# Two-layer transformer trunk with top-256 sparse attention and squared-ReLU MLPs

A Trainium2 kernel in Tile, and a series of changes to it. Each change is traced through the code, then its result is given.

The kernel keeps activations feature-major in SBUF and splits the fp32 operands of its GEMMs and attention products into a high and a low part, so that TensorE sums several products per tile in PSUM. In the first layer, index scores go to `sc`, `threshold` finds the 256th largest score bit by bit, and `mask` turns the scores into an additive bias. Attention then runs in units of one 128-token block and four heads: `unit` writes probabilities into `pj` buffers, and `pv_stream` transposes and multiplies them `LAG` = 2 units later. Python generators joined by `weave` fix the order in which instructions are issued. Dependencies on tiles and the generated semaphores order the engines from that issue order.

## The inputs

The reference program's inputs, by name, type and shape:

~~~text
x: float32 [1, 1024, 1024]
meta_tokens: float32 [16, 1024]
attn_norm: float32 [2, 1024]
mlp_norm: float32 [2, 1024]
mlp_w1: float32 [2, 1024, 4096]
mlp_w2: float32 [2, 4096, 1024]
a_w_in: float32 [1, 1024, 2120]
a_q_gain: float32 [1, 64]
a_k_gain: float32 [1, 64]
a_w_out: float32 [1, 1024, 1024]
kv_norm: float32 [1024]
kv_w: float32 [1024, 2064]
kv_f_bias: float32 [16]
kv_k_gain: float32 [64]
b_w_q: float32 [1, 1024, 1024]
b_q_gain: float32 [1, 64]
b_w_out: float32 [1, 1024, 1024]
~~~

## The kernel

This version passes the check below. Parts that the changes do not touch are left out, as marked.

~~~python
import math
from contextlib import ExitStack
from itertools import islice
import concourse.bass as bass
import concourse.tile as tile
from concourse import mybir
from concourse.masks import make_identity
from concourse._compat import with_exitstack
F32 = mybir.dt.float32
F32R = mybir.dt.float32r
I32 = mybir.dt.int32
AF = mybir.ActivationFunctionType
OP = mybir.AluOpType
PSUM = bass.MemoryType.PSUM
P = 128
D = 1024
NK = D // P
SEQ = 1024
NMETA = 16
T = SEQ + NMETA
NB = SEQ // P
NW = NB + 1
HD = 64
AH = 16
AG = 4
IH = 8
FF = 4096
TOPK = 256
EPS = 1e-6
NEG = -1.0e30
FAR = -3.0e38
BIG = 2.0 ** 100
QW, KW = 1024, 256
CH_A = ((0, 348), (348, 346), (694, 346))
CH_Q = ((NMETA, 342), (NMETA + 342, 342), (NMETA + 684, 340))
CH_B = ((NMETA, 512), (NMETA + 512, 512))
CH_V = ((0, NMETA + 256), (NMETA + 256, 256), (NMETA + 512, 256), (NMETA + 768, 256))
SQW = 348
LOOKB = 2
PACE = 1.0
LAGB = (6, 3)
FILLS = (5, 10, 7, 8)
BPB = (2, 2, 1, 1, 2, 2, 1, 1)
L = [NMETA + P * (b + 1) for b in range(NB)]
SC_OFF = {}
_o = 0
for _b in range(1, NB):
    SC_OFF[_b] = _o
    _o += L[_b]
SC_W = _o
WIN = [(0, NMETA)] + [(NMETA + P * b, P) for b in range(NB)]
ACT_SET = (2, 3, 5, 6)
LAG = 2
def chunks_of(n):
    parts = -(-n // 512)
    size = -(-n // parts)
    size += size % 2
    out, s = [], 0
    while s < n:
        out.append((s, min(size, n - s)))
        s += size
    return out
@with_exitstack
def trunk(ctx: ExitStack, tc: tile.TileContext, x, meta_tokens, attn_norm, mlp_norm, mlp_w1, mlp_w2,
# ... lines 65 to 70 left out
    cst = ctx.enter_context(tc.tile_pool(name="cst", bufs=1))
    ps = ctx.enter_context(tc.tile_pool(name="ps", bufs=1, space=PSUM))
    wp = ctx.enter_context(tc.tile_pool(name="wp", bufs=2))
    big = ctx.enter_context(tc.tile_pool(name="big", bufs=1))
    n_ps = [0]
    def bank(tag="ps"):
        n_ps[0] += 1
        return ps.tile([P, 512], F32, tag=tag, name=f"ps{n_ps[0]}", bufs={"ps": 4, "pt": 3, "po": 1}[tag])
    nc.scalar.preload_act_table_set("natural_log_exp_and_others")
    ident = cst.tile([P, P], F32, name="ident")
    make_identity(nc, ident)
    sel = cst.tile([P, P], F32, name="sel")
# ... lines 83 to 85 left out
    sel2 = cst.tile([P, 2], F32, name="sel2")
# ... lines 87 to 89 left out
    ones = cst.tile([P, P], F32, name="ones")
    nc.vector.memset(ones, 1.0 / D)
    eps = cst.tile([P, 1], F32, name="eps")
    nc.vector.memset(eps, EPS)
    gains = cst.tile([P, 6], F32, name="gains")
# ... lines 95 to 97 left out
    G_AQ, G_AK, G_BK, G_BQ = (gains[:, i:i + 1] for i in range(4))
    ng = cst.tile([P, 4, NK], F32, name="ng")
    for i, g in enumerate((mlp_norm[0], mlp_norm[1], kv_norm, attn_norm[1])):
        nc.sync.dma_start(ng[:, i, :], g.rearrange("(k p) -> p k", p=P), allow_slow_non_contiguous=True)
    def copy(dst, src, scale=1.0):
        nc.scalar.activation(dst, src, AF.Copy, scale=scale)
    def f32(ap):
        return ap.bitcast(F32)
    def split(hi, lo, src, pool=False):
        copy(hi, src)
        (nc.gpsimd if pool else nc.vector).tensor_tensor(lo, src, f32(hi), OP.subtract)
    n_w = [0]
    def w_tiles():
        n_w[0] += 1
        i = n_w[0]
        return (wp.tile([P, NK, P], F32, tag="wr", name=f"wr{i}"), wp.tile([P, NK, P], F32R, tag="wh", name=f"wh{i}"),
                wp.tile([P, NK, P], F32R, tag="wl", name=f"wl{i}"))
    def weights(w, c0, n, r0=0, gain=None, pool=False):
        raw, wh, wl = w_tiles()
        nc.sync.dma_start(raw[:, :, 0:n], w[r0:r0 + D, c0:c0 + n].rearrange("(k p) m -> p k m", p=P))
        if gain is not None:
            nc.gpsimd.tensor_tensor(raw[:, :, 0:n], raw[:, :, 0:n],
                                    gain.rearrange("p (k o) -> p k o", o=1).to_broadcast([P, NK, n]), OP.mult)
        split(wh[:, :, 0:n], wl[:, :, 0:n], raw[:, :, 0:n], pool)
        return wh, wl
    def wide_weights(w, c0, gain=None):
# ... lines 124 to 133 left out
        return out_
    def gemm(w, c0, n, xh, xl, chunks, evac, r0=0, gain=None, pool=False):
        wh, wl = weights(w, c0, n, r0, gain, pool)
        outs = [bank("pt" if n_w[0] % 2 else "ps") for _ in chunks]
        for k in range(NK):
            for j, (a, b) in enumerate(((wh, xh), (wh, xl), (wl, xh))):
                for o, (s, m) in zip(outs, chunks):
                    nc.tensor.matmul(o[0:n, 0:m], a[:, k, 0:n], b[:, k, s:s + m],
                                     start=(k == 0 and j == 0), stop=(k == NK - 1 and j == 2))
            if k == NK - 1:
                evac([(o, s, m) for o, (s, m) in zip(outs, chunks)])
            yield
    def gemm_c(w, c0, n, xh, xl, chunks, evac, gain=None, pool=False, fine=False):
        wh, wl = weights(w, c0, n, 0, gain, pool)
        post = None
# ... lines 149 to 165 left out
    def gemm_v(w, c0, xh, xl, evac, gain=None):
        ws = wide_weights(w, c0, gain)
        for t, (t0, n) in enumerate(WIN):
# ... lines 169 to 176 left out
            yield
    def weave(*gs):
        live = [[g[0], g[1], 0, g[2] if len(g) > 2 else 1.0] for g in gs]
        while live:
            x = min(live, key=lambda q: (q[2] + 0.5) / q[1] * q[3])
            if next(x[0], "end") == "end":
                live.remove(x)
            x[2] += 1
    def run(g):
        for _ in g:
            pass
    def pump(g, n):
        for _ in range(n):
            if next(g, "end") == "end":
                return False
        return True
    def chain(*gs):
        for g in gs:
            yield from g
    def alternate(a, b):
        live = True
        while live:
            live = False
            for g in (a, b):
                if next(g, "end") != "end":
                    live = True
                    yield
    def merge(a, na, b, nb):
        live = True
        while live:
            live = pump(a, na) | pump(b, nb)
    def newton(y, v, y2):
        nc.vector.scalar_tensor_tensor(y2, v, -0.5 * EPS, y2, OP.add, OP.mult)
        nc.vector.scalar_tensor_tensor(y, y2, 1.5, y, OP.add, OP.mult)
    def rsqrt_small(v, y, y2):
        nc.scalar.activation(y2, v, AF.Ln)
        nc.scalar.activation(y, y2, AF.Exp, scale=-0.5)
        nc.vector.tensor_tensor(y2, y, y, OP.mult)
        nc.vector.tensor_tensor(y2, y2, v, OP.mult)
        nc.vector.tensor_scalar(y2, y2, -0.5, 1.5, OP.mult, OP.add)
        nc.vector.tensor_tensor(y, y, y2, OP.mult)
    n_hn = [0]
    HW_ = 348
    def head_norm(hp, o, s, m, gain, dst, sqt, nb, ee=None):
        n_hn[0] += 1
        i = n_hn[0]
        src = o[:, 0:m]
        sq = sqt[:, 0:m]
        nc.scalar.activation(sq, src, AF.Square)
        return lambda: head_norm_rest(hp, i, src, sq, s, m, gain, dst, nb, ee)
    def head_norm_rest(hp, i, src, sq, s, m, gain, dst, nb, ee):
# ... lines 228 to 230 left out
        ln = hp.tile([P, HW_], F32, tag="ln", name=f"ln{i}", bufs=1)[:, 0:m]
        y = hp.tile([P, HW_], F32, tag="y", name=f"y{i}", bufs=1)[:, 0:m]
# ... lines 233 to 247 left out
    FULL = [P, NK, T]
    s3 = big.tile([P, IH, T], F32R, tag="A", name="qis")
    scb = big.tile(FULL, F32, tag="B", name="sc")
# ... lines 251 to 257 left out
    def scs(b):
        return sc[:, SC_OFF[b]:SC_OFF[b] + L[b]]
    att_in = tc.alloc_tile_pool(name="att_in", bufs=1, reuse_waits="tile")
    tri = att_in.tile([P, P], F32, name="tri")
# ... lines 262 to 264 left out
    va = att_in.tile([P, NW, AG, P], F32R, name="va")
    ka = att_in.tile([P, AG // 2, T], F32, name="ka")
    s8 = att_in.tile([P, 3, NW * AH], F32, name="s8")
    xp = tc.alloc_tile_pool(name="xp", bufs=1)
    xh = xp.tile(FULL, F32R, name="xh")
    xl = xp.tile(FULL, F32R, name="xl")
    def x_rows(t):
        return meta_tokens if t == 0 else x[P * (t - 1):P * t, :]
    with tc.tile_pool(name="p0", bufs=6) as p0:
        gB = p0.tile([P, D], F32, name="gB", bufs=1)
        for t, (t0, n) in enumerate(WIN):
            xt = p0.tile([P, D], F32, tag="xt", name=f"xt{t}")
# ... lines 277 to 279 left out
            sq = p0.tile([P, D], F32, tag="xsq", name=f"xsq{t}", bufs=1)
            st = p0.tile([P, 4], F32, tag="st", name=f"st{t}")
# ... lines 282 to 289 left out
            for c in range(2):
                pt = bank().rearrange("p (j q) -> p j q", j=4)
                for j in range(4):
                    k = 4 * c + j
                    nc.tensor.transpose(pt[:, j, 0:n], xt[0:n, k * P:(k + 1) * P], ident[0:n, 0:n])
                split(xh[:, 4 * c:4 * c + 4, t0:t0 + n], xl[:, 4 * c:4 * c + 4, t0:t0 + n], pt[:, :, 0:n])
    w_in = a_w_in[0]
    with tc.tile_pool(name="inw", bufs=2, reuse_waits="tile") as iw:
        rc = iw.tile([P, T], F32, name="rc", bufs=1)
        rs = iw.tile([P, T], F32, name="rs", bufs=1)
        nc.sync.dma_start(rc, rope_cos)
        nc.sync.dma_start(rs, rope_sin)
        def rope(src, dst, rows, name):
            rot = iw.tile([P, T], F32, tag="rot", name=f"rot{name}", bufs=1)
            for q in range(0, rows, 32):
                o = q ^ 32
                nc.sync.dma_start(rot[q:q + 32], src[o:o + 32])
            nc.gpsimd.tensor_tensor(rot[0:rows], rot[0:rows], rs[0:rows], OP.mult)
            nc.gpsimd.tensor_tensor(src[0:rows], src[0:rows], rc[0:rows], OP.mult)
            nc.vector.tensor_tensor(dst, src[0:rows], rot[0:rows], OP.add)
        trifar = iw.tile([P, P], F32, name="trifar", bufs=1)
        nc.vector.memset(trifar, 0.0)
        nc.gpsimd.affine_select(out=trifar, in_=trifar, pattern=[[-1, P]], compare_op=OP.is_ge, fill=FAR,
                                base=0, channel_multiplier=1)
        kih = iw.tile([P, T], F32R, name="kih", bufs=1)
        kil = iw.tile([P, T], F32R, name="kil", bufs=1)
        wsg = iw.tile([P, NB, IH], F32, name="wsg", bufs=1)
        wab = iw.tile([P, NB, IH], F32, name="wab", bufs=1)
        raws = {}
        def raw_tile(name, s):
            if s == 0:
                raws[name] = iw.tile([P, T], F32, tag="raw", name=f"raw_{name}")
            return raws[name]
        def ends(s):
            return s == CH_A[-1][0]
        def ki_evac(o, s, m):
# ... lines 326 to 328 left out
            if not ends(s):
                return
            rope(raw, raw[0:HD], HD, "ki")
            split(kih[0:HD], kil[0:HD], raw[0:HD])
            nc.sync.dma_start(f32(kih[HD:P]), f32(kih[0:HD]))
            nc.sync.dma_start(f32(kil[HD:P]), f32(kil[0:HD]))
            wt = bank()
            for b in range(1, NB):
                t0 = NMETA + P * b
                nc.tensor.transpose(wt[:, b * IH:b * IH + IH], wi[:, t0:t0 + P], ident[0:IH, 0:IH])
            wv = wt[:, IH:NB * IH].rearrange("p (b h) -> p b h", h=IH)
            nc.vector.tensor_scalar(wsg[:, 1:], wv, 0.0, 2.0, OP.is_ge, OP.mult)
            nc.vector.tensor_scalar(wsg[:, 1:], wsg[:, 1:], -1.0, None, OP.add)
            nc.vector.scalar_tensor_tensor(wab[:, 1:], wv, IH ** -0.5 * HD ** -0.5, wsg[:, 1:], OP.mult, OP.mult)
        def qi_evac(mi):
            def evac(o, s, m):
                raw = raw_tile(f"qi{mi}", s)
                copy(raw[:, s:s + m], o[:, 0:m])
                if not ends(s):
                    return
                rope(raw, raw, P, f"qi{mi}")
                e, o = 2 * mi, 2 * mi + 1
                copy(s3[0:HD, e], raw[0:HD])
                copy(s3[HD:P, o], raw[HD:P])
                nc.vector.tensor_tensor(s3[HD:P, e], raw[0:HD], f32(s3[0:HD, e]), OP.subtract)
                nc.vector.tensor_tensor(s3[0:HD, o], raw[HD:P], f32(s3[HD:P, o]), OP.subtract)
            return evac
        def k_evac(mi):
            def evac(o, s, m):
                raw = raw_tile(f"k{mi}", s)
                rest = head_norm(iw, o, s, m, G_AK, raw, sqa[:, s:], 1)
                def post():
                    rest()
                    if ends(s):
                        rope(raw, ka[:, mi], P, f"k{mi}")
                return post
            return evac
        def v_evac(t, n, o):
            split(va[0:n, t, :, 0:HD], va[0:n, t, :, HD:P], o[0:n, 0:KW].rearrange("p (g d) -> p g d", d=HD))
        rqb, qas = [], []
        def q_evac(mi):
            def evac(o, s, m):
                raw = raw_tile(f"q{mi}", s)
                nc.scalar.activation(sqa[:, s:s + m], o[:, 0:m], AF.Square)
                copy(raw[:, s:s + m], o[:, 0:m], G_AQ)
                if not ends(s):
                    return
                for t, (t0, n) in enumerate(WIN):
                    nc.tensor.matmul(rqb[0][:, t * AH + 2 * mi:t * AH + 2 * mi + 2], sqa[:, t0:t0 + P], sel2,
                                     start=True, stop=True)
                if mi == 0:
                    qas.append(big.tile(FULL, F32, tag="A", name="qa"))
                rope(raw, qas[0][:, mi], P, f"q{mi}")
            return evac
        def scores(b):
            sb = scs(b)
            t0 = NMETA + P * b
            for h in range(IH):
                for s, m in chunks_of(L[b]):
                    o = bank()
                    nc.tensor.matmul(o[:, 0:m], s3[:, h, t0:t0 + P], kih[:, s:s + m], start=True, stop=False)
                    nc.tensor.matmul(o[:, 0:m], s3[:, h, t0:t0 + P], kil[:, s:s + m], start=False, stop=True)
                    tm = iw.tile([P, 456], F32, tag="tm", name=f"tm{b}_{h}_{s}", bufs=2)
                    nc.scalar.activation(tm[:, 0:m], o[:, 0:m], AF.Relu, scale=wab[:, b, h:h + 1])
                    if h == 0:
                        nc.vector.tensor_scalar(sb[:, s:s + m], tm[:, 0:m], wsg[:, b, h:h + 1], None, OP.mult)
                    else:
                        nc.vector.scalar_tensor_tensor(sb[:, s:s + m], tm[:, 0:m], wsg[:, b, h:h + 1],
                                                       sb[:, s:s + m], OP.mult, OP.add)
                if h % 2:
                    yield
            nc.vector.tensor_tensor(sb[:, L[b] - P:], sb[:, L[b] - P:], trifar, OP.add)
        cand = iw.tile([P, 2, NB], I32, name="cand", bufs=1)
        flip = iw.tile([P, NB], I32, name="flip", bufs=1)
        cnt = iw.tile([P, 2, NB], F32, name="cnt", bufs=1)
        dlt = iw.tile([P, NB], I32, name="dlt", bufs=1)
        one = iw.tile([P, NB], I32, name="one", bufs=1)
        lim = iw.tile([P, NB], F32, name="lim", bufs=1)
        for b in range(1, NB):
            nc.vector.memset(lim[:, b:b + 1], float(L[b] - 2 * TOPK + 1 if b in ACT_SET else L[b] - TOPK))
        def count(b, dst, th, op):
            nc.vector.tensor_scalar(eqb[:, 0:L[b]], scs(b), th, None, op, OP.add, accum_out=dst[:, b:b + 1])
        def threshold(b0, b1):
            bs = slice(b0, b1)
            on_act = [b for b in range(b0, b1) if b in ACT_SET]
            on_dve = [b for b in range(b0, b1) if b not in ACT_SET]
            for b in range(b0, b1):
                count(b, cnt[:, 0], 0.0, OP.is_ge)
            nc.vector.tensor_scalar(dlt[:, bs], cnt[:, 0, bs], float(TOPK), -1.0, OP.is_lt, OP.mult)
            nc.vector.tensor_scalar(cand[:, 0, bs], dlt[:, bs], 1 << 30, None, OP.bitwise_xor)
            nc.vector.tensor_scalar(one[:, bs], dlt[:, bs], 2.0, 1.0, OP.mult, OP.add)
            yield
            cur = 0
            for bit in range(30, -1, -1):
                nxt = (1 << (bit - 1)) if bit else 0
                cf = cand[:, cur].bitcast(F32)
                for b in on_act:
                    nc.scalar.activation(ajunk[:, 0:L[b]], scs(b), AF.Sign, bias=cf[:, b:b + 1], scale=-1.0,
                                         accum_out=cnt[:, cur, b:b + 1])
                nc.vector.tensor_scalar(flip[:, bs], cand[:, cur, bs], nxt, None, OP.bitwise_xor)
                for b in on_dve:
                    count(b, cnt[:, cur], cf[:, b:b + 1], OP.is_lt)
                nc.vector.tensor_tensor(dlt[:, bs], cnt[:, cur, bs], lim[:, bs], OP.is_gt)
                nc.vector.scalar_tensor_tensor(cand[:, 1 - cur, bs], dlt[:, bs], bit, flip[:, bs],
                                               OP.logical_shift_left, OP.bitwise_xor)
                cur = 1 - cur
                yield
            up = cand[:, 1 - cur]
            nc.vector.tensor_tensor(up[:, bs], cand[:, cur, bs], one[:, bs], OP.add)
            for b in range(b0, b1):
                count(b, cnt[:, 0], up.bitcast(F32)[:, b:b + 1], OP.is_ge)
            nc.vector.tensor_scalar(dlt[:, bs], cnt[:, 0, bs], float(TOPK), None, OP.is_ge)
            nc.vector.tensor_tensor(one[:, bs], one[:, bs], dlt[:, bs], OP.mult)
            nc.vector.tensor_tensor(cand[:, cur, bs], cand[:, cur, bs], one[:, bs], OP.add)
            th = cand[:, cur].bitcast(F32)
            yield
            for b in range(b0, b1):
                mask(b, th)
                yield
        def mask(b, th):
            sb = scs(b)
            n = L[b]
            t = th[:, b:b + 1]
            count(b, cnt[:, 0], t, OP.is_gt)
            nc.vector.tensor_scalar(eqb[:, 0:n], sb, t, None, OP.is_equal)
            nc.vector.tensor_tensor_scan(rank[:, 0:n], eqb[:, 0:n], eqb[:, 0:n], 0.0, OP.add, OP.max)
            nc.vector.tensor_scalar(cnt[:, 1, b:b + 1], cnt[:, 0, b:b + 1], -1.0, float(TOPK), OP.mult, OP.add)
            nc.vector.scalar_tensor_tensor(eqb[:, 0:n], rank[:, 0:n], cnt[:, 1, b:b + 1], eqb[:, 0:n],
                                           OP.is_le, OP.mult)
            nc.vector.scalar_tensor_tensor(rank[:, 0:n], sb, t, eqb[:, 0:n], OP.is_gt, OP.add)
            nc.gpsimd.tensor_scalar(sb, rank[:, 0:n], -NEG, NEG, OP.mult, OP.add)
            nc.gpsimd.tensor_tensor(sb[:, n - P:], sb[:, n - P:], tri, OP.add)
        def a_gemm(c0, n, evac):
            return gemm_c(w_in, c0, n, xh, xl, CH_A, evac, pool=True)
        run(a_gemm(QW + 2 * KW + 512, HD + IH, ki_evac))
        for mi in range(IH // 2):
            run(a_gemm(QW + 2 * KW + mi * P, P, qi_evac(mi)))
        run(chain(*[a_gemm(QW + mi * P, P, k_evac(mi)) for mi in range(2)]))
        weave((chain(*[scores(b) for b in range(1, 5)]), 16), (gemm_v(w_in, QW + KW, xh, xl, v_evac), 9))
        rqb.append(bank())
        thr = threshold(1, 5)
        weave((chain(*[scores(b) for b in range(5, NB)]), 12),
              (chain(*[a_gemm(mi * P, P, q_evac(mi)) for mi in range(2)]), 6), (thr, 37))
        if "sc" in dbg:
            nc.sync.dma_start(dbg["sc"], sc[:, 0:SC_W])
        weave((threshold(5, NB), 36), (chain(*[a_gemm(mi * P, P, q_evac(mi)) for mi in range(2, QW // P)]), 18))
        qa = qas[0]
        rv, ry, ry2 = (s8[:, i] for i in range(3))
        nc.vector.tensor_scalar(rv, rqb[0][:, 0:NW * AH], EPS, None, OP.add)
        rsqrt_small(rv, ry, ry2)
        nc.vector.tensor_scalar(rv, ry, HD ** -0.5, None, OP.mult)
        nc.vector.tensor_scalar(ry2, ry, -(HD ** -0.5), None, OP.mult)
        sp8, sn8 = rv, ry2
        nc.vector.memset(bias0[:, 0:NMETA], 0.0)
        nc.vector.tensor_copy(bias0[:, NMETA:L[0]], tri)
    xp.release()
    if "qa" in dbg:
        nc.sync.dma_start(dbg["qa"], qa)
        nc.sync.dma_start(dbg["ka"], ka)
        nc.sync.dma_start(dbg["bias"], sc[:, 0:SC_W])
    with tc.tile_pool(name="atw", bufs=2, reuse_waits="tile") as aw:
        ks = aw.tile([P, AG, 2, T], F32R, name="ks", bufs=1)
        for g in range(AG):
            p0_, p1_ = HD * (g % 2), HD * (g % 2) + HD
            o0, o1 = HD - p0_, P - p0_
            split(ks[p0_:p1_, g, 0], ks[p0_:p1_, g, 1], ka[p0_:p1_, g // 2])
            nc.sync.dma_start(f32(ks[o0:o1, g]), f32(ks[p0_:p1_, g]))
        def q_stack(t0, name):
            qs = aw.tile([P, AH, P], F32R, tag="qs", name=f"qs{name}")
            qb = qa[:, :, t0:t0 + P]
            copy(qs[0:HD, 0::2], qb[0:HD])
            copy(qs[HD:P, 1::2], qb[HD:P])
            nc.gpsimd.tensor_tensor(qs[HD:P, 0::2], qb[0:HD], f32(qs[0:HD, 0::2]), OP.subtract)
            nc.gpsimd.tensor_tensor(qs[0:HD, 1::2], qb[HD:P], f32(qs[HD:P, 1::2]), OP.subtract)
            return qs
        def pv_out(po, g, t0, n, name):
            pov = po[:, 0:4 * n].rearrange("p (i e q) -> p i e q", i=2, e=2)
            for c0, e in ((0, 0), (HD, 1)):
                dst = qa[c0:c0 + HD, 2 * g:2 * g + 2, t0:t0 + n]
                copy(dst, pov[HD - c0:P - c0, :, e])
                nc.vector.tensor_tensor(dst, dst, pov[c0:c0 + HD, :, e], OP.add)
        def meta_block():
            qs = q_stack(0, "m")
            o = bank()
            M = NMETA
            for h in range(AH):
                for v in range(2):
                    nc.tensor.matmul(o[:, h * M:h * M + M], qs[:, h, :], ks[:, h // 4, v, 0:M],
                                     start=(v == 0), stop=(v == 1))
            pm = aw.tile([M, AH * M + P], F32, name="pm", bufs=1)
            nc.vector.memset(pm, 0.0)
            p3 = pm[:, 0:AH * M].rearrange("p (h s) -> p h s", s=M)
            o3 = o[0:M, 0:AH * M].rearrange("p (h s) -> p h s", s=M)
            st = aw.tile([M, 2, AH], F32, name="stm", bufs=1)
            tb = tri[0:M, 0:M].rearrange("p (o s) -> p o s", o=1).to_broadcast([M, AH, M])
            def bc(a):
                return a.rearrange("p (h o) -> p h o", o=1).to_broadcast([M, AH, M])
            nc.vector.tensor_tensor(p3, o3, bc(sp8[0:M, 0:AH]), OP.mult)
            nc.vector.tensor_tensor(p3, p3, tb, OP.add)
            nc.vector.reduce_max(st[:, 0], p3, axis=mybir.AxisListType.X)
            nc.vector.tensor_tensor(p3, p3, bc(st[:, 0]), OP.subtract)
            nc.scalar.activation(p3, p3, AF.Exp)
            nc.vector.reduce_sum(st[:, 1], p3, axis=mybir.AxisListType.X)
            nc.vector.reciprocal(st[:, 1], st[:, 1])
            nc.vector.tensor_tensor(p3, p3, bc(st[:, 1]), OP.mult)
            pt = bank()
            for h in range(AH):
                nc.tensor.transpose(pt[:, h * M:h * M + M], pm[:, h * M:h * M + P], ident[0:M, 0:M])
            th = aw.tile([M, 2, AH * M], F32R, name="thm", bufs=1)
            split(th[:, 0], th[:, 1], pt[0:M, 0:AH * M])
            for g in range(AG):
                po = bank()
                for v in range(2):
                    nc.tensor.matmul(po[:, 0:4 * M], va[0:M, 0, g, :], th[:, v, 4 * g * M:4 * g * M + 4 * M],
                                     start=(v == 0), stop=(v == 1))
                pv_out(po, g, 0, M, f"m{g}")
        pbuf = [aw.tile([P, T], F32, name=f"pb{i}", bufs=1) for i in range(8)]
        pbuf += [spare[:, i * T:i * T + T] for i in range(2)] + [ka[:, i] for i in range(2)]
        n_p = [0]
        def unit(b, g, qs, pr):
            n = L[b]
            bias = bias0 if b == 0 else scs(b)
            cs = chunks_of(n)
            mx = aw.tile([P, 4, 4], F32, tag="mx", name=f"mx{b}_{g}")
            nm = aw.tile([P, 4, 4], F32, tag="nm", name=f"nm{b}_{g}", bufs=3)
            w = (b + 1) * AH + 4 * g
            for j in range(4):
                h = 4 * g + j
                pj = pbuf[n_p[0] % len(pbuf)]
                n_p[0] += 1
                pr.append(pj)
                for ci, (s, m) in enumerate(cs):
                    o = bank()
                    for v in range(2):
                        nc.tensor.matmul(o[:, 0:m], qs[:, h, :], ks[:, g, v, s:s + m], start=(v == 0), stop=(v == 1))
                    dst = nm[:, 0, j:j + 1] if ci == len(cs) - 1 else mx[:, j, ci:ci + 1]
                    nc.vector.tensor_tensor_reduce(pj[:, s:s + m], o[:, 0:m], bias[:, s:s + m], 1.0,
                                                   2.0 * NEG if ci == 0 else mx[:, j, ci - 1:ci], OP.add, OP.max, dst)
                    yield
                if j % 2:
                    pair = slice(j - 1, j + 1)
                    nc.vector.tensor_tensor(nm[:, 1, pair], nm[:, 0, pair], sn8[:, w + j - 1:w + j + 1], OP.mult)
                    for i in (j - 1, j):
                        nc.scalar.activation(pr[i][:, 0:n], pr[i][:, 0:n], AF.Exp, bias=nm[:, 1, i:i + 1],
                                             scale=sp8[:, w + i:w + i + 1], accum_out=nm[:, 2, i:i + 1])
                    nc.vector.reciprocal(nm[:, 3, pair], nm[:, 2, pair])
                    for i in (j - 1, j):
                        nc.gpsimd.tensor_scalar(pr[i][:, 0:n], pr[i][:, 0:n], nm[:, 3, i:i + 1], 0.0, OP.mult, OP.add)
                    yield
        LOOK = 2
        def pv_stream(units):
            steps = [(b, g, pr, kb) for b, g, pr in units for kb in range(b + 2)]
            ths = {}
            def front(i):
                b, g, pr, kb = steps[i]
                rows = NMETA if kb == 0 else P
                c0 = 0 if kb == 0 else NMETA + P * (kb - 1)
                pt = bank("pt")
                for j in range(4):
                    nc.tensor.transpose(pt[:, j * P:j * P + P], pr[j][:, c0:c0 + P], ident)
                th = aw.tile([P, 2, 512], F32R, tag="th", name=f"th{b}_{g}_{kb}", bufs=3)
                split(th[0:rows, 0], th[0:rows, 1], pt[0:rows])
                ths[i] = th
            for i in range(LOOK):
                front(i)
            for i, (b, g, pr, kb) in enumerate(steps):
                if i + LOOK < len(steps):
                    front(i + LOOK)
                if kb == 0:
                    po = bank("po")
                rows = NMETA if kb == 0 else P
                th = ths.pop(i)
                for v in range(2):
                    nc.tensor.matmul(po, va[0:rows, kb, g, :], th[0:rows, v], start=(kb == 0 and v == 0),
                                     stop=(kb == b + 1 and v == 1))
                if kb == b + 1:
                    pv_out(po, g, NMETA + P * b, P, f"{b}_{g}")
                yield
        meta_block()
        units = [(b, g, []) for b in range(NB) for g in range(AG)]
        pvs = pv_stream(units)
        n_s = {}
        for u, (b, g, pr) in enumerate(units):
            if g == 0:
                qs = q_stack(NMETA + P * b, str(b))
            if u < LAG:
                run(unit(b, g, qs, pr))
            else:
                bp = units[u - LAG][0]
                weave((unit(b, g, qs, pr), 4 * len(chunks_of(L[b])) + 2), (islice(pvs, bp + 2), bp + 2))
        run(pvs)
    att_in.release()
    if "att" in dbg:
        nc.sync.dma_start(dbg["att"], qa)
    ep = tc.alloc_tile_pool(name="ep", bufs=1, reuse_waits="tile")
    def feed(h, mi, gain, s0, xh, xl, acc, name):
        sl = h[:, mi, s0:]
        if gain is None:
            split(xh[:, mi, s0:], xl[:, mi, s0:], sl)
        else:
            g = gain[:, mi:mi + 1]
            copy(xh[:, mi, s0:], sl, g)
            nc.vector.scalar_tensor_tensor(xl[:, mi, s0:], sl, g, f32(xh[:, mi, s0:]), OP.mult, OP.subtract)
        if mi == 0:
            nc.scalar.activation(acc[:, s0:], sl, AF.Square)
        else:
            sq = ep.tile([P, T], F32, tag="sq", name=f"fsq{name}{mi}")
            nc.scalar.activation(sq[:, s0:], sl, AF.Square)
            nc.gpsimd.tensor_tensor(acc[:, s0:], acc[:, s0:], sq[:, s0:], OP.add)
    def mean_square(acc, chunks):
        for s, m in chunks:
            ss = bank()
            nc.tensor.matmul(ss[:, 0:m], ones, acc[:, s:s + m], start=True, stop=True)
            nc.vector.tensor_scalar(acc[:, s:s + m], ss[:, 0:m], EPS, None, OP.add)
    def project_out(att, w, h, chunks, s0, xh, xl, acc, gain, resid, name):
        with tc.tile_pool(name=f"op{name}", bufs=1, reuse_waits="tile") as op:
            ah = op.tile(FULL, F32R, name=f"ah{name}")
            al = op.tile(FULL, F32R, name=f"al{name}")
# ... lines 647 to 650 left out
            def out_evac(mi):
                def evac(outs):
                    for o, s, m in outs:
                        nc.vector.tensor_tensor(h[:, mi, s:s + m], h[:, mi, s:s + m], o[:, 0:m], OP.add)
                    feed(h, mi, gain, s0, xh, xl, acc, name)
                return evac
            run(chain(*[gemm(w, mi * P, P, ah, al, chunks, out_evac(mi)) for mi in range(NK)]))
    def x_transposed(op):
        for t, (t0, n) in enumerate(WIN):
            xt = op.tile([P, D], F32, tag="xt2", name=f"xt2{t}", bufs=3)
            nc.sync.dma_start(xt[0:n], x_rows(t))
            for c in range(2):
                pt = bank().rearrange("p (j q) -> p j q", j=4)
                for j in range(4):
                    k = 4 * c + j
                    nc.tensor.transpose(pt[:, j, 0:n], xt[0:n, k * P:(k + 1) * P], ident[0:n, 0:n])
                copy(ht[:, 4 * c:4 * c + 4, t0:t0 + n], pt[:, :, 0:n])
    ht = big.tile(FULL, F32, tag="B", name="ht")
    xh = big.tile(FULL, F32R, tag="A", name="xh0")
    xl = ep.tile(FULL, F32R, tag="xl", name="xl0")
    acc = ep.tile([P, T], F32, tag="acc", name="acc0")
# ... lines 672 to 674 left out
    def mlp(h, layer, chunks, s0, xh, xl, acc, after):
        w1, w2 = mlp_w1[layer], mlp_w2[layer]
        with tc.tile_pool(name=f"mlp{layer}", bufs=2, reuse_waits="tile") as mp:
            rh = mp.tile(FULL, F32R, name=f"rh{layer}", bufs=1)
            rl = mp.tile(FULL, F32R, name=f"rl{layer}", bufs=1)
            mean_square(acc, chunks)
            r2 = mp.tile([P, T], F32, name=f"r2{layer}", bufs=1)
            for s, m in chunks:
                nc.vector.reciprocal(r2[:, s:s + m], acc[:, s:s + m])
            acc2 = ep.tile([P, T], F32, tag="acc", name=f"acc{layer + 1}") if layer == 0 else None
            def up_evac(c, mi):
                def evac(outs):
                    for o, s, m in outs:
                        r = mp.tile([P, 512], F32, tag="r", name=f"r{layer}{c}{mi}_{s}")
                        nc.scalar.activation(r[:, 0:m], o[:, 0:m], AF.Relu)
                        nc.gpsimd.tensor_tensor(r[:, 0:m], r[:, 0:m], r[:, 0:m], OP.mult)
                        split(rh[:, mi, s:s + m], rl[:, mi, s:s + m], r[:, 0:m])
                return evac
            def down_evac(c, mi):
                last = c == FF // D - 1
                def evac(outs):
                    for o, s, m in outs:
                        u = mp.tile([P, 512], F32, tag="u", name=f"u{layer}{c}{mi}_{s}")
                        nc.vector.tensor_tensor(u[:, 0:m], o[:, 0:m], r2[:, s:s + m], OP.mult)
                        (nc.vector if last else nc.gpsimd).tensor_tensor(h[:, mi, s:s + m], h[:, mi, s:s + m],
                                                                         u[:, 0:m], OP.add)
                    if last and layer == 0:
                        after(mp, mi, acc2)
                return evac
# ... lines 704 to 715 left out
    def to_b(mp, mi, acc2):
        if mi == 0:
            xb["h"] = big.tile(FULL, F32R, tag="A", name="xhb")
            xb["l"] = ep.tile(FULL, F32R, tag="xl", name="xlb")
        feed(ht, mi, None, 0, xb["h"], xb["l"], acc2, "b")
# ... lines 721 to 727 left out
    G_KV, G_ATT = ng[:, 2], ng[:, 3]
    with tc.tile_pool(name="bw", bufs=2, reuse_waits="tile") as bw:
        mean_square(vb_, CH_A)
        rt = bw.tile([P, 3, NW], F32, name="rt", bufs=1)
# ... lines 732 to 740 left out
        cq = bw.tile([P, NB, AH], F32, name="cq", bufs=1)
        sqb = ep.tile([P, T], F32, tag="sq", name="sqb")
        def f_evac(outs):
            z = bw.tile([P, T], F32, tag="kr", name="z")
            c8 = bw.tile([P, T], F32, tag="kr", name="c8")
            fb = bw.tile([P, 1], F32, name="fb", bufs=1)
# ... lines 747 to 766 left out
        def sq_tile():
            i = n_hn[0] % 2
            return sqb[:, i * SQW:i * SQW + SQW]
        def bk_evac(mi):
            def evac(o, s, m):
                if s == 0:
                    kr[mi] = bw.tile([P, T], F32, tag="kr", name=f"kr{mi}")
                return head_norm(bw, o, s, m, G_BK, kr[mi], sq_tile(), 2, vb_)
            return evac
        vst = {}
        def bv_evac(t):
            def evac(o, s, m):
                if s == 0:
                    vst[t] = bw.tile([P, NW, 2, P], F32R, tag="bvs", name=f"bvs{t}")
                raw = sqb[:, 2 * SQW:2 * SQW + m]
                copy(raw, o[:, 0:m])
                return lambda: v_rest(t, raw, s, m)
            return evac
        def v_rest(t, raw, s, m):
                pt = bank().rearrange("p (j q) -> p j q", j=4)
                ws = [(w, t0, n) for w, (t0, n) in enumerate(WIN) if s <= t0 < s + m]
                for j, (w, t0, n) in enumerate(ws):
                    nc.tensor.transpose(pt[0:n, j, :], raw[:, t0 - s:t0 - s + n], ident)
                for j, (w, t0, n) in enumerate(ws):
                    src = pt[0:n, j].rearrange("p (i d) -> p i d", i=2)
                    hi, lo = vst[t][0:n, w, :, 0:HD], vst[t][0:n, w, :, HD:P]
                    copy(hi, src, rtok[0:n, w:w + 1])
                    nc.vector.scalar_tensor_tensor(lo, src, rtok[0:n, w:w + 1], f32(hi), OP.mult, OP.subtract)
        qb_ = big.tile(FULL, F32, tag="B", name="qb")
        def bq_evac(mi):
            def evac(o, s, m):
                return head_norm(bw, o, s, m, G_BQ, qb_[:, mi], sq_tile(), 2, vb_)
            return evac
        def q_gemm(t):
            return gemm_c(b_w_q[0], t * P, P, xh, xl, CH_Q, bq_evac(t), gain=G_ATT, fine=True)
        def k_gemm(t):
            return gemm_c(kv_w, t * P, P, xh, xl, CH_A, bk_evac(t), gain=G_KV, fine=True)
        def v_gemm(t):
            return gemm_c(kv_w, D + t * P, P, xh, xl, CH_V, bv_evac(t), gain=G_KV, fine=True)
        def qkv(t):
            return chain(q_gemm(t), k_gemm(t), v_gemm(t))
# ... lines 808 to 813 left out
        def stage_0(h):
            t = h // 2
            a0, a1 = HD * (h % 2), HD * (h % 2) + HD
            o0, o1 = HD - a0, P - a0
            ks = bw.tile([P, 2, K0], F32R, tag="bk0", name=f"bk0{h}")
            split(ks[a0:a1, 0], ks[a0:a1, 1], kr[t][a0:a1, 0:K0])
            nc.sync.dma_start(f32(ks[o0:o1]), f32(ks[a0:a1]))
            cb = bw.tile([P, T], F32, tag="bcb", name=f"bcb{h}", bufs=1)
            nc.sync.dma_start(cb, cdr[h:h + 1, :].to_broadcast([P, T]))
            return ks, cb, stage_q(h, 0)
        def stage_1(h):
            t = h // 2
            a0, a1 = HD * (h % 2), HD * (h % 2) + HD
            o0, o1 = HD - a0, P - a0
            ks = bw.tile([P, 2, 512], F32R, tag="bk1", name=f"bk1{h}", bufs=1)
            split(ks[a0:a1, 0], ks[a0:a1, 1], kr[t][a0:a1, K0:])
            nc.sync.dma_start(f32(ks[o0:o1]), f32(ks[a0:a1]))
            return ks, stage_q(h, 1)
        def stage_q(h, half):
            a0, a1 = HD * (h % 2), HD * (h % 2) + HD
            o0, o1 = HD - a0, P - a0
            qs = bw.tile([P, 512], F32R, tag=f"bq{half}", name=f"bq{h}_{half}", bufs=1)
            q = qb_[a0:a1, h // 2, NMETA + 512 * half:NMETA + 512 * half + 512]
            copy(qs[a0:a1], q)
            nc.vector.tensor_tensor(qs[o0:o1], q, f32(qs[a0:a1]), OP.subtract)
            return qs
        def fox_unit(h, half, st, pr):
            mx = bw.tile([P, 4, 4], F32, tag="bmx", name=f"bmx{h}_{half}")
            nm = bw.tile([P, 4, 4], F32, tag="bnm", name=f"bnm{h}_{half}", bufs=3)
            cb = st[0][1]
            qs = st[half][-1]
            for j in range(4):
                b = 4 * half + j
                n = L[b]
                pj = bw.tile([P, n], F32, tag=f"bp{b}", name=f"bp{b}_{h}", bufs=BPB[b])
# ... lines 849 to 876 left out
        def fox_stream(units):
            steps = [(h, half, pr, kb) for h, half, pr in units for kb in range(4 * half + 5)]
            ths = {}
            def front(i):
                h, half, pr, kb = steps[i]
                rows = NMETA if kb == 0 else P
                c0 = 0 if kb == 0 else NMETA + P * (kb - 1)
                j0 = max(0, kb - 1 - 4 * half)
                pt = bank("pt")
                for j in range(j0, 4):
                    nc.tensor.transpose(pt[:, j * P:j * P + P], pr[j][:, c0:c0 + P], ident)
                th = bw.tile([P, 2, 512], F32R, tag="bth", name=f"bth{h}_{half}_{kb}", bufs=LOOKB + 1)
                split(th[0:rows, 0, j0 * P:], th[0:rows, 1, j0 * P:], pt[0:rows, j0 * P:])
                ths[i] = th, rows, j0
# ... lines 891 to 936 left out
    h2 = big.tile(FULL, F32, tag="A", name="h2")
    nc.sync.dma_start(h2[:, :, NMETA:], hsp[:, :, NMETA:])
    xl = ep.tile(FULL, F32R, tag="xl", name="xl1")
    acc = ep.tile([P, T], F32, tag="acc", name="acc9")
    xh = big.tile(FULL, F32R, tag="B", name="xh1")
    project_out(qb_, b_w_out[0], h2, CH_B, NMETA, xh, xl, acc, ng[:, 1], None, "o")
    def to_out(mp, mi, _):
        ot = mp.tile([P, NB, P], F32, tag="ot", name=f"ot{mi}")
        for half in range(2):
            pt = bank()
            for j in range(4):
                t0 = NMETA + P * (4 * half + j)
                nc.tensor.transpose(pt[:, j * P:j * P + P], h2[:, mi, t0:t0 + P], ident)
            copy(ot[:, 4 * half:4 * half + 4], pt.rearrange("p (j q) -> p j q", j=4))
        nc.sync.dma_start(out[:, mi * P:mi * P + P].rearrange("(b p) d -> p b d", p=P), ot)
    mlp(h2, 1, CH_B, NMETA, xh, xl, acc, to_out)
    ep.release()
_INS = ["x", "meta_tokens", "attn_norm", "mlp_norm", "mlp_w1", "mlp_w2", "a_w_in", "a_q_gain", "a_k_gain",
        "a_w_out", "kv_norm", "kv_w", "kv_f_bias", "kv_k_gain", "b_w_q", "b_q_gain", "b_w_out"]
_OUT = (1, 1024, 1024)
def rope_tables():
    import numpy as np
    half = HD // 2
    inv = np.float32(1.0) / np.power(10000.0, np.arange(0, HD, 2) / HD).astype(np.float32)
    ang = (np.arange(T, dtype=np.float32)[None, :] * inv[:, None]).astype(np.float64)
    cos, sin = np.cos(ang).astype(np.float32), np.sin(ang).astype(np.float32)
    c = np.concatenate([cos] * 4, axis=0)
    s = np.concatenate([-sin, sin] * 2, axis=0)
    assert c.shape == (4 * half, T)
    return np.ascontiguousarray(c), np.ascontiguousarray(s)
def kernel(**inputs):
# ... lines 968 to 976 left out
    for name, a in named:
        arrays[f"in_{name}_dram"] = a
        args.append(nc.dram_tensor(f"in_{name}_dram", a.shape, _mybir.dt.from_np(a.dtype), kind="ExternalInput").ap())
    args.append(nc.dram_tensor("out_0_dram", _OUT, _mybir.dt.float32, kind="ExternalOutput").ap())
# ... lines 981 to 985 left out
~~~

## The check

Each version is built for the chip and then run in the instruction-level simulator with its race detector on. The run must end, and the outputs must be finite and agree with the reference within bounds. A version can fail by a data race (a PSUM bank conflict among them), a semaphore race, a deadlock, NaN or inf, wrong values, a read of memory that it has not written, or a refusal by the build. The simulator fills memory that was never written with NaN and refuses most reads of bytes that still belong to an earlier tile. Tile gives a tile its slot at its first write; tiles of one tag take their slots in the order in which the code first writes them, while other ready work may be reordered; a deadlock over slots is found when the kernel is built.

## Change 1, to the kernel above

~~~diff
--- before.py
+++ after.py
@@ -398,12 +398,12 @@
                 if h % 2:
                     yield
             nc.vector.tensor_tensor(sb[:, L[b] - P:], sb[:, L[b] - P:], trifar, OP.add)
-        cand = iw.tile([P, 2, NB], I32, name="cand", bufs=1)
-        flip = iw.tile([P, NB], I32, name="flip", bufs=1)
-        cnt = iw.tile([P, 2, NB], F32, name="cnt", bufs=1)
-        dlt = iw.tile([P, NB], I32, name="dlt", bufs=1)
-        one = iw.tile([P, NB], I32, name="one", bufs=1)
-        lim = iw.tile([P, NB], F32, name="lim", bufs=1)
+        cand = att_in.tile([P, 2, NB], I32, name="cand")
+        flip = att_in.tile([P, NB], I32, name="flip", bufs=1)
+        cnt = att_in.tile([P, 2, NB], F32, name="cnt", bufs=1)
+        dlt = att_in.tile([P, NB], I32, name="dlt", bufs=1)
+        one = att_in.tile([P, NB], I32, name="one", bufs=1)
+        lim = att_in.tile([P, NB], F32, name="lim", bufs=1)
         for b in range(1, NB):
             nc.vector.memset(lim[:, b:b + 1], float(L[b] - 2 * TOPK + 1 if b in ACT_SET else L[b] - TOPK))
         def count(b, dst, th, op):
~~~

The change allocates the threshold tiles `cand`, `flip`, `cnt`, `dlt`, `one` and `lim` from `att_in` instead of `iw`. Two things are to be checked: whether `att_in`, opened before `xp` and `iw`, can hold the six tiles with all live pools still fitting in SBUF, and whether each tile, `cand` without its `bufs=1` included, keeps one buffer whose columns are written before they are read.

The six tiles take 64 + 32 + 64 + 32 + 32 + 32 = 256 bytes per partition. `att_in` is open whenever `iw` is, so in that phase the bytes only change pools. There `xp` holds 66,560 bytes and the printed `iw` tiles, the six included, held 36,832, together 103,392. Afterwards `atw` stands in their place with 99,264 bytes; 256 more makes 99,520, below what already fits beside the same `cst`, `wp` and `big`. `xp` with the printed `p0` tiles, 99,424, also stays below it. The move fits.

`att_in` is made with `bufs=1`, so `cand` takes one buffer by default, and each `tile` call runs once. `threshold` uses columns 1 to 4, then 5 to 7. `count` fills `cnt[:, 0]`, `dlt` comes from it, and `cand[:, 0, bs]` and `one` come from `dlt`. Each bit fills `flip` and, through `on_act` and `on_dve`, every `cnt[:, cur]` column before the comparison with `lim`, which a memset wrote. Column 0 is never read, and `att_in.release()` follows the last reader.

Verdict: it passes the check.

Result: the version passed the check.

## Change 2, on top of change 1

~~~diff
--- before.py
+++ after.py
@@ -48,9 +48,12 @@
     SC_OFF[_b] = _o
     _o += L[_b]
 SC_W = _o
+SPARE = NK * T - SC_W
 WIN = [(0, NMETA)] + [(NMETA + P * b, P) for b in range(NB)]
 ACT_SET = (2, 3, 5, 6)
 LAG = 2
+THR_Q = 16
+THR_A = (1, 1, 1, 1, 1)
 def chunks_of(n):
     parts = -(-n // 512)
     size = -(-n // parts)
@@ -471,7 +474,8 @@
               (chain(*[a_gemm(mi * P, P, q_evac(mi)) for mi in range(2)]), 6), (thr, 37))
         if "sc" in dbg:
             nc.sync.dma_start(dbg["sc"], sc[:, 0:SC_W])
-        weave((threshold(5, NB), 36), (chain(*[a_gemm(mi * P, P, q_evac(mi)) for mi in range(2, QW // P)]), 18))
+        thr = threshold(5, NB)
+        weave((islice(thr, THR_Q), THR_Q), (chain(*[a_gemm(mi * P, P, q_evac(mi)) for mi in range(2, QW // P)]), 18))
         qa = qas[0]
         rv, ry, ry2 = (s8[:, i] for i in range(3))
         nc.vector.tensor_scalar(rv, rqb[0][:, 0:NW * AH], EPS, None, OP.add)
@@ -488,14 +492,15 @@
         nc.sync.dma_start(dbg["bias"], sc[:, 0:SC_W])
     with tc.tile_pool(name="atw", bufs=2, reuse_waits="tile") as aw:
         ks = aw.tile([P, AG, 2, T], F32R, name="ks", bufs=1)
-        for g in range(AG):
-            p0_, p1_ = HD * (g % 2), HD * (g % 2) + HD
-            o0, o1 = HD - p0_, P - p0_
-            split(ks[p0_:p1_, g, 0], ks[p0_:p1_, g, 1], ka[p0_:p1_, g // 2])
-            nc.sync.dma_start(f32(ks[o0:o1, g]), f32(ks[p0_:p1_, g]))
-        def q_stack(t0, name):
-            qs = aw.tile([P, AH, P], F32R, tag="qs", name=f"qs{name}")
-            qb = qa[:, :, t0:t0 + P]
+        for i, (s, e) in enumerate(((0, L[1]), (L[1], L[4]), (L[4], T))):
+            for g in range(AG):
+                p0_, p1_ = HD * (g % 2), HD * (g % 2) + HD
+                o0, o1 = HD - p0_, P - p0_
+                split(ks[p0_:p1_, g, 0, s:e], ks[p0_:p1_, g, 1, s:e], ka[p0_:p1_, g // 2, s:e], pool=i > 0)
+                nc.sync.dma_start(f32(ks[o0:o1, g, :, s:e]), f32(ks[p0_:p1_, g, :, s:e]))
+        def q_stack(t0, n, name):
+            qs = aw.tile([P, AH, n], F32R, tag=f"qs{n}", name=f"qs{name}", bufs=2 if n == P else 1)
+            qb = qa[:, :, t0:t0 + n]
             copy(qs[0:HD, 0::2], qb[0:HD])
             copy(qs[HD:P, 1::2], qb[HD:P])
             nc.gpsimd.tensor_tensor(qs[HD:P, 0::2], qb[0:HD], f32(qs[0:HD, 0::2]), OP.subtract)
@@ -508,12 +513,12 @@
                 copy(dst, pov[HD - c0:P - c0, :, e])
                 nc.vector.tensor_tensor(dst, dst, pov[c0:c0 + HD, :, e], OP.add)
         def meta_block():
-            qs = q_stack(0, "m")
+            qs = q_stack(0, NMETA, "m")
             o = bank()
             M = NMETA
             for h in range(AH):
                 for v in range(2):
-                    nc.tensor.matmul(o[:, h * M:h * M + M], qs[:, h, :], ks[:, h // 4, v, 0:M],
+                    nc.tensor.matmul(o[0:M, h * M:h * M + M], qs[:, h, :], ks[:, h // 4, v, 0:M],
                                      start=(v == 0), stop=(v == 1))
             pm = aw.tile([M, AH * M + P], F32, name="pm", bufs=1)
             nc.vector.memset(pm, 0.0)
@@ -531,11 +536,13 @@
             nc.vector.reduce_sum(st[:, 1], p3, axis=mybir.AxisListType.X)
             nc.vector.reciprocal(st[:, 1], st[:, 1])
             nc.vector.tensor_tensor(p3, p3, bc(st[:, 1]), OP.mult)
+            yield
             pt = bank()
             for h in range(AH):
                 nc.tensor.transpose(pt[:, h * M:h * M + M], pm[:, h * M:h * M + P], ident[0:M, 0:M])
             th = aw.tile([M, 2, AH * M], F32R, name="thm", bufs=1)
             split(th[:, 0], th[:, 1], pt[0:M, 0:AH * M])
+            yield
             for g in range(AG):
                 po = bank()
                 for v in range(2):
@@ -543,7 +550,7 @@
                                      start=(v == 0), stop=(v == 1))
                 pv_out(po, g, 0, M, f"m{g}")
         pbuf = [aw.tile([P, T], F32, name=f"pb{i}", bufs=1) for i in range(8)]
-        pbuf += [spare[:, i * T:i * T + T] for i in range(2)] + [ka[:, i] for i in range(2)]
+        pbuf += [ka[:, i] for i in range(2)] + [spare[:, i * T:i * T + T] for i in range(2)]
         n_p = [0]
         def unit(b, g, qs, pr):
             n = L[b]
@@ -554,7 +561,7 @@
             w = (b + 1) * AH + 4 * g
             for j in range(4):
                 h = 4 * g + j
-                pj = pbuf[n_p[0] % len(pbuf)]
+                pj = pbuf[n_p[0] % (len(pbuf) if b > 4 else 10)]
                 n_p[0] += 1
                 pr.append(pj)
                 for ci, (s, m) in enumerate(cs):
@@ -604,18 +611,25 @@
                 if kb == b + 1:
                     pv_out(po, g, NMETA + P * b, P, f"{b}_{g}")
                 yield
-        meta_block()
+        meta = meta_block()
         units = [(b, g, []) for b in range(NB) for g in range(AG)]
         pvs = pv_stream(units)
-        n_s = {}
+        qs = {0: q_stack(NMETA, P, "0")}
         for u, (b, g, pr) in enumerate(units):
-            if g == 0:
-                qs = q_stack(NMETA + P * b, str(b))
-            if u < LAG:
-                run(unit(b, g, qs, pr))
-            else:
-                bp = units[u - LAG][0]
-                weave((unit(b, g, qs, pr), 4 * len(chunks_of(L[b])) + 2), (islice(pvs, bp + 2), bp + 2))
+            if g == 1 and b + 1 < NB:
+                qs[b + 1] = q_stack(NMETA + P * (b + 1), P, str(b + 1))
+            todo = [(unit(b, g, qs[b], pr), 4 * len(chunks_of(L[b])) + 2)]
+            if u >= LAG:
+                n = units[u - LAG][0] + 2
+                todo.append((islice(pvs, n), n))
+            if b < 5:
+                n = min(THR_A[b], 36)
+                todo.append((islice(thr, n), n))
+            weave(*todo)
+            if u == 20 - 1:
+                run(thr)
+            if u in (5, 6, 7):
+                next(meta, None)
         run(pvs)
     att_in.release()
     if "att" in dbg:
~~~

The change carries `threshold(5, NB)` into the attention loop, runs `meta_block` in steps there, and picks `pj` from ten buffers while `b <= 4`, from twelve afterwards. Two things are to be checked: whether the masks in `scs(b)` for blocks 5 to 7 are complete before `unit` reads them, and whether each `pj` keeps its unit's probabilities until `pv_stream` has transposed them.

`threshold(5, NB)` yields 36 times: one start, 31 bits, one step after the last bit, three masks. `islice(thr, THR_Q)` takes 16, and units 0 to 19 take `THR_A[b]` = 1 each, which makes 36; `run(thr)` stands after unit 19. In the version it starts from, the threshold tiles live in `att_in`, released after `run(pvs)`. Unit 20 is the first to read `scs(5)`, so the masks are complete.

`pbuf` holds `pb0` to `pb7` at 0 to 7, `ka` at 8 and 9, `spare` at 10 and 11. Unit 19 takes counts 76 to 79 modulo 10, entries 6, 7, 8, 9. At b = 5 the modulus becomes 12 while `n_p[0]` runs on: unit 20 takes 80 to 83, entries 8, 9, 10, 11.

`pv_stream` works on unit 18 during unit 20. With `LOOK = 2`, its steps 4 and 5, keys 0.75 and 0.92, issue unit 19's first transposes. Unit 20 has by key 0.45 filled, exponentiated and normalised entries 8 and 9. The transposes of unit 19's `pr[2]` and `pr[3]` wait for those writes and read another block's probabilities, so block 4 is wrong.

Verdict: it gives wrong values.

Result: the version gave wrong values.

~~~text
output 0 (1, 1024, 1024): relative error 4.705e-01 (under 2e-2 is asked for); farthest at (0, 513, 244): -38.63418960571289 for 11.45784854888916
~~~

## Change 3, on top of change 1

This one passes the check and is taken as given; later changes start from it.

~~~diff
--- before.py
+++ after.py
@@ -48,9 +48,12 @@
     SC_OFF[_b] = _o
     _o += L[_b]
 SC_W = _o
+SPARE = NK * T - SC_W
 WIN = [(0, NMETA)] + [(NMETA + P * b, P) for b in range(NB)]
 ACT_SET = (2, 3, 5, 6)
 LAG = 2
+THR_Q = 16
+THR_A = (1, 1, 1, 1, 1)
 def chunks_of(n):
     parts = -(-n // 512)
     size = -(-n // parts)
@@ -471,7 +474,8 @@
               (chain(*[a_gemm(mi * P, P, q_evac(mi)) for mi in range(2)]), 6), (thr, 37))
         if "sc" in dbg:
             nc.sync.dma_start(dbg["sc"], sc[:, 0:SC_W])
-        weave((threshold(5, NB), 36), (chain(*[a_gemm(mi * P, P, q_evac(mi)) for mi in range(2, QW // P)]), 18))
+        thr = threshold(5, NB)
+        weave((islice(thr, THR_Q), THR_Q), (chain(*[a_gemm(mi * P, P, q_evac(mi)) for mi in range(2, QW // P)]), 18))
         qa = qas[0]
         rv, ry, ry2 = (s8[:, i] for i in range(3))
         nc.vector.tensor_scalar(rv, rqb[0][:, 0:NW * AH], EPS, None, OP.add)
@@ -488,14 +492,15 @@
         nc.sync.dma_start(dbg["bias"], sc[:, 0:SC_W])
     with tc.tile_pool(name="atw", bufs=2, reuse_waits="tile") as aw:
         ks = aw.tile([P, AG, 2, T], F32R, name="ks", bufs=1)
-        for g in range(AG):
-            p0_, p1_ = HD * (g % 2), HD * (g % 2) + HD
-            o0, o1 = HD - p0_, P - p0_
-            split(ks[p0_:p1_, g, 0], ks[p0_:p1_, g, 1], ka[p0_:p1_, g // 2])
-            nc.sync.dma_start(f32(ks[o0:o1, g]), f32(ks[p0_:p1_, g]))
-        def q_stack(t0, name):
-            qs = aw.tile([P, AH, P], F32R, tag="qs", name=f"qs{name}")
-            qb = qa[:, :, t0:t0 + P]
+        for i, (s, e) in enumerate(((0, L[1]), (L[1], L[4]), (L[4], T))):
+            for g in range(AG):
+                p0_, p1_ = HD * (g % 2), HD * (g % 2) + HD
+                o0, o1 = HD - p0_, P - p0_
+                split(ks[p0_:p1_, g, 0, s:e], ks[p0_:p1_, g, 1, s:e], ka[p0_:p1_, g // 2, s:e], pool=i > 0)
+                nc.sync.dma_start(f32(ks[o0:o1, g, :, s:e]), f32(ks[p0_:p1_, g, :, s:e]))
+        def q_stack(t0, n, name):
+            qs = aw.tile([P, AH, n], F32R, tag=f"qs{n}", name=f"qs{name}", bufs=2 if n == P else 1)
+            qb = qa[:, :, t0:t0 + n]
             copy(qs[0:HD, 0::2], qb[0:HD])
             copy(qs[HD:P, 1::2], qb[HD:P])
             nc.gpsimd.tensor_tensor(qs[HD:P, 0::2], qb[0:HD], f32(qs[0:HD, 0::2]), OP.subtract)
@@ -508,12 +513,12 @@
                 copy(dst, pov[HD - c0:P - c0, :, e])
                 nc.vector.tensor_tensor(dst, dst, pov[c0:c0 + HD, :, e], OP.add)
         def meta_block():
-            qs = q_stack(0, "m")
+            qs = q_stack(0, NMETA, "m")
             o = bank()
             M = NMETA
             for h in range(AH):
                 for v in range(2):
-                    nc.tensor.matmul(o[:, h * M:h * M + M], qs[:, h, :], ks[:, h // 4, v, 0:M],
+                    nc.tensor.matmul(o[0:M, h * M:h * M + M], qs[:, h, :], ks[:, h // 4, v, 0:M],
                                      start=(v == 0), stop=(v == 1))
             pm = aw.tile([M, AH * M + P], F32, name="pm", bufs=1)
             nc.vector.memset(pm, 0.0)
@@ -531,11 +536,13 @@
             nc.vector.reduce_sum(st[:, 1], p3, axis=mybir.AxisListType.X)
             nc.vector.reciprocal(st[:, 1], st[:, 1])
             nc.vector.tensor_tensor(p3, p3, bc(st[:, 1]), OP.mult)
+            yield
             pt = bank()
             for h in range(AH):
                 nc.tensor.transpose(pt[:, h * M:h * M + M], pm[:, h * M:h * M + P], ident[0:M, 0:M])
             th = aw.tile([M, 2, AH * M], F32R, name="thm", bufs=1)
             split(th[:, 0], th[:, 1], pt[0:M, 0:AH * M])
+            yield
             for g in range(AG):
                 po = bank()
                 for v in range(2):
@@ -543,8 +550,12 @@
                                      start=(v == 0), stop=(v == 1))
                 pv_out(po, g, 0, M, f"m{g}")
         pbuf = [aw.tile([P, T], F32, name=f"pb{i}", bufs=1) for i in range(8)]
-        pbuf += [spare[:, i * T:i * T + T] for i in range(2)] + [ka[:, i] for i in range(2)]
-        n_p = [0]
+        kaf = ka.rearrange("p c t -> p (c t)")
+        free = SPARE - T
+        pa = [spare[:, free:free + T]] + [kaf[:, i * L[4]:i * L[4] + L[4]] for i in range(3)]
+        pb = [spare[:, free:free + T], ka[:, 0], ka[:, 1], rank]
+        def p_tiles(u, b):
+            return (pbuf[0:4], pbuf[4:8], pa if b <= 4 else pb)[u % 3]
         def unit(b, g, qs, pr):
             n = L[b]
             bias = bias0 if b == 0 else scs(b)
@@ -554,8 +565,7 @@
             w = (b + 1) * AH + 4 * g
             for j in range(4):
                 h = 4 * g + j
-                pj = pbuf[n_p[0] % len(pbuf)]
-                n_p[0] += 1
+                pj = p_tiles(AG * b + g, b)[j]
                 pr.append(pj)
                 for ci, (s, m) in enumerate(cs):
                     o = bank()
@@ -604,18 +614,25 @@
                 if kb == b + 1:
                     pv_out(po, g, NMETA + P * b, P, f"{b}_{g}")
                 yield
-        meta_block()
+        meta = meta_block()
         units = [(b, g, []) for b in range(NB) for g in range(AG)]
         pvs = pv_stream(units)
-        n_s = {}
+        qs = {0: q_stack(NMETA, P, "0")}
         for u, (b, g, pr) in enumerate(units):
-            if g == 0:
-                qs = q_stack(NMETA + P * b, str(b))
-            if u < LAG:
-                run(unit(b, g, qs, pr))
-            else:
-                bp = units[u - LAG][0]
-                weave((unit(b, g, qs, pr), 4 * len(chunks_of(L[b])) + 2), (islice(pvs, bp + 2), bp + 2))
+            if g == 1 and b + 1 < NB:
+                qs[b + 1] = q_stack(NMETA + P * (b + 1), P, str(b + 1))
+            todo = [(unit(b, g, qs[b], pr), 4 * len(chunks_of(L[b])) + 2)]
+            if u >= LAG:
+                n = units[u - LAG][0] + 2
+                todo.append((islice(pvs, n), n))
+            if b < 5:
+                n = min(THR_A[b], 36)
+                todo.append((islice(thr, n), n))
+            weave(*todo)
+            if u == 20 - 1:
+                run(thr)
+            if u in (5, 6, 7):
+                next(meta, None)
         run(pvs)
     att_in.release()
     if "att" in dbg:
~~~

## Change 4, on top of change 3

~~~diff
--- before.py
+++ after.py
@@ -302,14 +302,17 @@
         rs = iw.tile([P, T], F32, name="rs", bufs=1)
         nc.sync.dma_start(rc, rope_cos)
         nc.sync.dma_start(rs, rope_sin)
-        def rope(src, dst, rows, name):
-            rot = iw.tile([P, T], F32, tag="rot", name=f"rot{name}", bufs=1)
+        raws, rots = {}, {}
+        def rope(src, dst, rows, name, s=0, m=T):
+            if s == 0:
+                rots[name] = iw.tile([P, T], F32, tag="rot", name=f"rot{name}", bufs=1)
+            rot, src, c, sn = (t[0:rows, s:s + m] for t in (rots[name], src, rc, rs))
             for q in range(0, rows, 32):
                 o = q ^ 32
                 nc.sync.dma_start(rot[q:q + 32], src[o:o + 32])
-            nc.gpsimd.tensor_tensor(rot[0:rows], rot[0:rows], rs[0:rows], OP.mult)
-            nc.gpsimd.tensor_tensor(src[0:rows], src[0:rows], rc[0:rows], OP.mult)
-            nc.vector.tensor_tensor(dst, src[0:rows], rot[0:rows], OP.add)
+            nc.gpsimd.tensor_tensor(rot, rot, sn, OP.mult)
+            nc.gpsimd.tensor_tensor(src, src, c, OP.mult)
+            nc.vector.tensor_tensor(dst[:, s:s + m], src, rot, OP.add)
         trifar = iw.tile([P, P], F32, name="trifar", bufs=1)
         nc.vector.memset(trifar, 0.0)
         nc.gpsimd.affine_select(out=trifar, in_=trifar, pattern=[[-1, P]], compare_op=OP.is_ge, fill=FAR,
@@ -318,7 +321,6 @@
         kil = iw.tile([P, T], F32R, name="kil", bufs=1)
         wsg = iw.tile([P, NB, IH], F32, name="wsg", bufs=1)
         wab = iw.tile([P, NB, IH], F32, name="wab", bufs=1)
-        raws = {}
         def raw_tile(name, s):
             if s == 0:
                 raws[name] = iw.tile([P, T], F32, tag="raw", name=f"raw_{name}")
@@ -374,14 +376,17 @@
                 raw = raw_tile(f"q{mi}", s)
                 nc.scalar.activation(sqa[:, s:s + m], o[:, 0:m], AF.Square)
                 copy(raw[:, s:s + m], o[:, 0:m], G_AQ)
+                if mi == 0 and s == 0:
+                    qas.append(big.tile(FULL, F32, tag="A", name="qa"))
+                if mi >= 6:
+                    rope(raw, qas[0][:, mi], P, f"q{mi}", s, m)
                 if not ends(s):
                     return
                 for t, (t0, n) in enumerate(WIN):
                     nc.tensor.matmul(rqb[0][:, t * AH + 2 * mi:t * AH + 2 * mi + 2], sqa[:, t0:t0 + P], sel2,
                                      start=True, stop=True)
-                if mi == 0:
-                    qas.append(big.tile(FULL, F32, tag="A", name="qa"))
-                rope(raw, qas[0][:, mi], P, f"q{mi}")
+                if mi < 6:
+                    rope(raw, qas[0][:, mi], P, f"q{mi}")
             return evac
         def scores(b):
             sb = scs(b)
@@ -492,19 +497,21 @@
         nc.sync.dma_start(dbg["bias"], sc[:, 0:SC_W])
     with tc.tile_pool(name="atw", bufs=2, reuse_waits="tile") as aw:
         ks = aw.tile([P, AG, 2, T], F32R, name="ks", bufs=1)
-        for i, (s, e) in enumerate(((0, L[1]), (L[1], L[4]), (L[4], T))):
+        def k_stack(s, e, pool):
             for g in range(AG):
                 p0_, p1_ = HD * (g % 2), HD * (g % 2) + HD
                 o0, o1 = HD - p0_, P - p0_
-                split(ks[p0_:p1_, g, 0, s:e], ks[p0_:p1_, g, 1, s:e], ka[p0_:p1_, g // 2, s:e], pool=i > 0)
+                split(ks[p0_:p1_, g, 0, s:e], ks[p0_:p1_, g, 1, s:e], ka[p0_:p1_, g // 2, s:e], pool)
                 nc.sync.dma_start(f32(ks[o0:o1, g, :, s:e]), f32(ks[p0_:p1_, g, :, s:e]))
+        k_stack(0, L[1], False)
         def q_stack(t0, n, name):
             qs = aw.tile([P, AH, n], F32R, tag=f"qs{n}", name=f"qs{name}", bufs=2 if n == P else 1)
             qb = qa[:, :, t0:t0 + n]
             copy(qs[0:HD, 0::2], qb[0:HD])
             copy(qs[HD:P, 1::2], qb[HD:P])
-            nc.gpsimd.tensor_tensor(qs[HD:P, 0::2], qb[0:HD], f32(qs[0:HD, 0::2]), OP.subtract)
-            nc.gpsimd.tensor_tensor(qs[0:HD, 1::2], qb[HD:P], f32(qs[HD:P, 1::2]), OP.subtract)
+            eng = nc.vector if t0 < L[1] else nc.gpsimd
+            eng.tensor_tensor(qs[HD:P, 0::2], qb[0:HD], f32(qs[0:HD, 0::2]), OP.subtract)
+            eng.tensor_tensor(qs[0:HD, 1::2], qb[HD:P], f32(qs[HD:P, 1::2]), OP.subtract)
             return qs
         def pv_out(po, g, t0, n, name):
             pov = po[:, 0:4 * n].rearrange("p (i e q) -> p i e q", i=2, e=2)
@@ -631,6 +638,10 @@
             weave(*todo)
             if u == 20 - 1:
                 run(thr)
+            if u == 0:
+                k_stack(L[1], L[4], False)
+            if u == 1:
+                k_stack(L[4], T, True)
             if u in (5, 6, 7):
                 next(meta, None)
         run(pvs)
~~~

The change applies `rope` per chunk for the last two query tiles, issues later `k_stack` ranges after the first units, and moves early `q_stack` subtractions to the vector engine. Two things are to be checked: whether every `ks` column is written, and its `ka` source read, before a unit uses `ks` or overwrites `ka`, and whether each chunk's `rot` copy takes `raw` before its in-place multiply.

`k_stack(0, L[1], False)` fills `ks` columns 0 to 271 before any unit; blocks 0 and 1 read 144 and 272 columns, `meta_block` 16. Columns 272 to 655 follow unit 0 and 656 to 1039 follow unit 1. Their first readers are unit 8, with `L[2]` = 400, and unit 20, with `L[5]` = 784. `p_tiles` first hands out `ka` at u = 2, where `u % 3` is 2; every `split` that reads `ka` is issued by then, and the tracked dependency holds the overwrite behind those reads. Both halves hold.

For `mi >= 6`, `copy` writes `raw[:, s:s + m]` and `rope` follows on those columns. `o = q ^ 32` exchanges partitions within a column, so a chunk needs no other chunk. The four DMAs that read `src` are issued before `nc.gpsimd.tensor_tensor(src, src, c, OP.mult)`. The Trainium skill's page "DMA: Bandwidth & Descriptors" makes the full completion count the sign that a DMA is done; the generated semaphore holds the multiply for it. Chunks of 348, 346 and 346 cover all 1040 columns of `qa[:, mi]`.

Verdict: it passes the check.

Result: the version passed the check.
